# A change to a kernel

A Trainium2 kernel in Tile for eight cores. Each change is traced through the code before it is run; then its result is given, and at the end why.

## The inputs

From the reference program:

~~~python
D_MODEL = 1024
BATCH = 1
SEQ = 4096
DEPTH = 1
N_META = 16
LRU_WIDTH = 1024
LRU_HEADS = 8
LRU_BLOCK = LRU_WIDTH // LRU_HEADS
CONV_WIDTH = 4
LRU_C = 8.0
RET_HEADS = 8
RET_QK_DIM = 64
RET_V_DIM = 128
RET_QK_WIDTH = RET_HEADS * RET_QK_DIM
RET_WIDTH = RET_HEADS * RET_V_DIM
CHUNK = 128
ROPE_BASE = 10000.0
MIX_WIDTH = LRU_WIDTH + RET_WIDTH
SPLIT_SIZES = (LRU_WIDTH, LRU_WIDTH, RET_QK_WIDTH, RET_QK_WIDTH, RET_WIDTH, RET_WIDTH)
IN_WIDTH = sum(SPLIT_SIZES)
EPS = 1e-6
kernel_name = 'hymba_style_rglru_retention_hybrid'
_first_inputs = setup_float32
_narrow_inputs = setup_float32
~~~

The reference program's inputs, by name, type and shape, before any split over the cores:

~~~text
x: bfloat16 [1, 4096, 1024]
meta_tokens: bfloat16 [16, 1024]
norm_gain: bfloat16 [1, 1024]
w_in: bfloat16 [1, 1024, 5120]
conv_w: bfloat16 [1, 4, 1024]
conv_b: bfloat16 [1, 1024]
w_rg: bfloat16 [1, 8, 128, 128]
b_rg: bfloat16 [1, 1024]
w_ig: bfloat16 [1, 8, 128, 128]
b_ig: bfloat16 [1, 1024]
lru_lambda: bfloat16 [1, 1024]
ret_norm_gain: bfloat16 [1, 1024]
w_out: bfloat16 [1, 2048, 1024]
final_norm_gain: bfloat16 [1024]
~~~

## The kernel

This version passes the check below. Parts that the changes do not touch are left out, as marked.

~~~python
import numpy as np
import ml_dtypes
import concourse.bass as bass
import concourse.tile as tile
from concourse import mybir
from concourse.kernels.custom_comms.operand import get_peer_info
from concourse.libnrt import PhysicalAddress, logical_to_physical_core_id
F32 = mybir.dt.float32
BF = mybir.dt.bfloat16
ACT = mybir.ActivationFunctionType
ALU = mybir.AluOpType
GROUPS = [list(range(8))]
NT = 528
PRE = 16
EPS = 1e-6
SET_EXP = "exp_and_others"
SET_LN = "natural_log_exp_and_others"
SET_SQRT = "sqrt_and_others"
SET_SILU = "silu_and_others"
C_LX, C_LG, C_Q, C_K, C_V, C_RG = 0, 1024, 2048, 2560, 3072, 4096
def input_shard_spec():
    return {}
def _tables():
# ... lines 24 to 32 left out
    mask = np.where(i[None, None, None, :] >= i[:, None, None, None], kin[:, :, :, None], 0.0)
# ... lines 34 to 48 left out
    cf = np.zeros((8, 128, 251), np.float32)
    for r in range(8):
        w = np.zeros((128, 4, 7))
        for j in range(7):
            if j < r:
                w[:, :, j] = np.exp(512.0 * (r - j) * logg)[head_pj]
        cf[r, :, 0:32] = kdec.reshape(128, 32)
        cf[r, :, 32:60] = w.reshape(128, 28)
        m = (np.arange(7) < r).astype(np.float32)
        cf[r, :, 60:67] = m * (np.arange(7) > 0)
        cf[r, :, 67:74] = (1 - m) * (np.arange(7) > 0)
        cf[r, :, 74:81] = m
        f = 1.0 if r == 0 else 0.0
        cf[r, :, 81] = f
        cf[r, :, 82] = 1 - f
        dec = np.exp((271.0 - np.arange(16))[:, None] * logg[None, :]) / 8.0 * f
        cf[r, :16, 83:91] = dec
        cf[r, :, 91:123] = epsk.reshape(128, 32)
        cf[r, :, 123:251] = (p[:, None] // 8) == (p[None, :] // 8)
    wd = np.zeros((8, 128, 28, 128), np.float32)
    wd[:, np.arange(128), :, np.arange(128)] = cf[:, :, 32:60].transpose(1, 0, 2)
    return cb, cs, cf, wd.astype(ml_dtypes.bfloat16)
def _peer0(arm):
    base = arm.logical - arm.logical % 8
    return PhysicalAddress.from_phys(
        logical_to_physical_core_id(base, arm.node_id_4), node_id=arm.node_id_4
    )
def kernel(tc: tile.TileContext, ins: dict, outs: list) -> None:
    nc = tc.nc
    PE, DVE, SC, PL, SP = nc.tensor, nc.vector, nc.scalar, nc.gpsimd, nc.sync
# ... lines 79 to 83 left out
    d_wd = nc.inline_tensor(twd, name="tab_wd")
    d_cf = nc.inline_tensor(tf, name="tab_f")
    from contextlib import ExitStack
    with ExitStack() as es:
        cst = es.enter_context(tc.sbuf_pool(name="cst", bufs=1))
        wp = es.enter_context(tc.sbuf_pool(name="wp", bufs=6))
        big = es.enter_context(tc.sbuf_pool(name="big", bufs=1))
        drp = es.enter_context(tc.tile_pool(name="drp", bufs=1, space=bass.MemoryType.DRAM))
        ps1 = es.enter_context(ExitStack())
        psA = ps1.enter_context(tc.psum_pool(name="psA", bufs=2))
        psB = ps1.enter_context(tc.psum_pool(name="psB", bufs=4))
        pid = SP.partition_id()
        cb = cst.tile([128, 4096], BF, name="cb")
        ident = cst.tile([128, 128], BF, name="ident")
        maskb = cb[:].rearrange("p (n j a c) -> p n a j c", n=4, j=4, a=2)
        cs = cst.tile([128, 2, NT], BF, name="cs")
        cf = cst.tile([128, 251], F32, name="cf")
        kdec = cf[:, 0:32].rearrange("p (n h) -> p n h", n=4)
        wU = cf[:, 32:60]
        mA, nA, mH = cf[:, 60:67], cf[:, 67:74], cf[:, 74:81]
        flg, nflg = cf[:, 81:82], cf[:, 82:83]
        mdec = cf[:16, 83:91]
        rowsum = cf[:, 123:251]
        epsk = cf[:, 91:123].rearrange("p (n h) -> p n h", n=4)
        xs = big.tile([128, 4, 1024], BF, name="xs")
        fg = cst.tile([128, 1024], BF, name="fg")
        wd = big.tile([128, 28, 128], BF, name="wd")
        with tc.sbuf_pool(name="st", bufs=1) as st:
            warm = st.tile([128, 512], BF, name="warm")
            DVE.memset(warm[:], 0.0)
            wps = psB.tile([128, 512], F32, name="wps", tag="B")
            for n in range(16):
                PE.matmul(wps[:], warm[:, 0:128], warm[:], start=True, stop=True)
            vrowN = st.tile([8, 128], BF, name="vrowN")
            vrowA = st.tile([72, 128], BF, name="vrowA")
            xp = st.tile([128, 128], BF, name="xp")
            mt = st.tile([128, 128], BF, name="mt")
            def vload(eng, dst, nm):
                eng.dma_start(out=dst, in_=ins[nm][0, :].rearrange("(t c) -> t c", c=128))
            def load_x(eng, reg, c):
                eng.dma_start(out=xs[:, c, :], in_=x[0, bass.ds(reg * 512 + c * 128, 128), :])
            SC.dma_start(out=ident[:], in_=d_cb[:, 0:128])
            vload(SC, vrowN[:], "norm_gain")
            pid_a = SC.partition_id()
            load_x(SP, pid, 0)
            load_x(SC, pid_a, 2)
            load_x(SP, pid, 1)
            load_x(SC, pid_a, 3)
            SC.preload_act_table_set(SET_LN)
            SP.dma_start(
                out=xp[:],
                in_=x[0, bass.ds(((pid + 7) % 8) * 512 + 496, 16), :].rearrange("t (b c) -> (t b) c", c=128),
            )
            SP.dma_start(out=cf[:], in_=d_cf[bass.ds(pid, 1), :, :].rearrange("o p f -> p (o f)"))
            PL.dma_start(out=mt[:], in_=meta[:, :].rearrange("t (b c) -> (t b) c", c=128))
            PL.dma_start(out=vrowA[0:32, :], in_=ins["conv_w"][0].rearrange("k (t c) -> (k t) c", c=128))
            for n, nm in enumerate(["conv_b", "b_rg", "b_ig", "lru_lambda", "ret_norm_gain"]):
                vload(PL, vrowA[32 + n * 8 : 40 + n * 8, :], nm)
            PL.dma_start(out=fg[:], in_=ins["final_norm_gain"][:].unsqueeze(0).to_broadcast([128, 1024]))
            def load_w(col, name, parts=1):
                t = wp.tile([128, 8, 512], BF, name=name, tag="w")
                n = 512 // parts
                for b in range(parts):
                    SP.dma_start(
                        out=t[:, :, b * n : (b + 1) * n],
                        in_=w_in[0, :, col + b * n : col + (b + 1) * n].rearrange("(k p) c -> p k c", p=128),
                    )
                return t
            w_lx = [load_w(C_LX, "wlx0", 2)]
            w_k = load_w(C_K, "wk")
            wg = big.tile([128, 2, 8, 128], BF, name="wg")
            SP.dma_start(out=wg[:, 0], in_=ins["w_rg"][0].rearrange("h i j -> i h j"))
            SP.dma_start(out=wg[:, 1], in_=ins["w_ig"][0].rearrange("h i j -> i h j"))
            w_lx.append(load_w(C_LX + 512, "wlx1"))
            SP.dma_start(out=cs[:], in_=d_cs[bass.ds(pid, 1)].rearrange("o p a t -> p (o a) t"))
            w_v = [load_w(C_V + 512 * i, f"wv{i}") for i in range(2)]
            w_q = load_w(C_Q, "wq")
            SP.dma_start(out=cb[:], in_=d_cb[:, 128:4224])
            SP.dma_start(out=wd[:], in_=d_wd[bass.ds(pid, 1)].rearrange("o p i c -> p (o i) c"))
            w_lg = [load_w(C_LG + 512 * i, f"wlg{i}") for i in range(2)]
            w_rg = [load_w(C_RG + 512 * i, f"wrg{i}") for i in range(2)]
            w_o = []
            for e in range(2):
                for hf in range(2):
                    t = wp.tile([128, 8, 512], BF, name=f"wo{e}{hf}", tag="w")
                    SP.dma_start(
                        out=t[:],
                        in_=w_out[0, e * 1024 : (e + 1) * 1024, hf * 512 : (hf + 1) * 512].rearrange(
                            "(k p) c -> p k c", p=128
                        ),
                    )
                    w_o.append(t)
            vec = cst.tile([128, 10, 8], F32, name="vec")
            cw = [vec[:, n, :] for n in range(4)]
            convb, lam, rgain, gain = vec[:, 4, :], vec[:, 7, :], vec[:, 8, :], vec[:, 9, :]
            hb = cst.tile([128, 2, 8], F32, name="hb")
            uT = big.tile([128, 8, NT], BF, name="uT")
            xpre = st.tile([128, 128], BF, name="xpre")
            ss = st.tile([128, 5], F32, name="ss")
            rs = st.tile([128, 5], F32, name="rs")
            def sumsq(c, eng):
                src, w = (xs[:, c], 1024) if c < 4 else (xpre[:], 128)
                junk = st.tile([128, 1024], BF, name=f"junk{eng}")
                if eng == 0:
                    SC.activation(junk[:, 0:w], src, ACT.Square, accum_out=ss[:, c : c + 1])
                else:
                    DVE.scalar_tensor_tensor(
                        junk[:, 0:w], src, 1.0, src, ALU.mult, ALU.mult, accum_out=ss[:, c : c + 1]
                    )
            def rstd(c0, c1, src=None):
                SC.activation(
                    rs[:, c0:c1], ss[:, c0:c1] if src is None else src, ACT.Ln, scale=1.0 / 1024, bias=EPS
                )
                SC.activation(rs[:, c0:c1], rs[:, c0:c1], ACT.Exp, scale=-0.5)
            def warmup(n):
                for _ in range(n):
                    PE.matmul(wps[:], warm[:, 0:128], warm[:], start=True, stop=True)
            tps = {}
            def norm_x(c):
                xn = st.tile([128, 1024], BF, name="xn", tag="xn", bufs=2)
                DVE.tensor_scalar(xn[:], xs[:, c], rs[:, c : c + 1], None, ALU.mult)
                return xn
            def norm_t(c, xn, evac):
                tp = psB.tile([128, 8, 128], BF, name="tp", tag="B")
                for k in range(8):
                    PE.transpose(tp[:, k, :], xn[:, k * 128 : (k + 1) * 128], ident[:])
                if c < 3:
                    warmup(2)
                c0 = PRE + c * 128
                DVE.tensor_tensor(
                    uT[:, 0:5, c0 : c0 + 128],
                    tp[:, 0:5, :],
                    gain[:, 0:5].unsqueeze(2).to_broadcast([128, 5, 128]),
                    ALU.mult,
                )
                tps[c] = tp
                if evac:
                    norm_e(c)
            def norm_e(c):
                c0 = PRE + c * 128
                for k in range(5, 8):
                    SC.activation(uT[:, k, c0 : c0 + 128], tps[c][:, k, :], ACT.Copy, scale=gain[:, k : k + 1])
            order = tc.manual_schedule(engines={mybir.EngineType.Activation})
            order.__enter__()
            with tc.manual_schedule(engines={mybir.EngineType.DVE}):
                sumsq(0, 0)
                sumsq(1, 1)
                rstd(0, 2)
                vps = psB.tile([128, 80], BF, name="vps", tag="B")
                PE.transpose(vps[:, 0:8], vrowN[:], ident[:8, :8])
                xn0 = norm_x(0)
                xn1 = norm_x(1)
                DVE.tensor_copy(gain, vps[:, 0:8])
                norm_t(0, xn0, False)
                DVE.tensor_scalar(xpre[:], xp[:], nflg, None, ALU.mult)
                DVE.scalar_tensor_tensor(xpre[:], mt[:], flg, xpre[:], ALU.mult, ALU.add)
                sumsq(2, 0)
                sumsq(4, 0)
                rsp = psB.tile([128, 1], F32, name="rsp", tag="B")
                PE.matmul(rsp[:], rowsum, ss[:, 4:5], start=True, stop=True)
                norm_e(0)
                rstd(4, 5, rsp[:])
                norm_t(1, xn1, True)
                xnp = st.tile([128, 128], BF, name="xnp")
                DVE.tensor_scalar(xnp[:], xpre[:], rs[:, 4:5], None, ALU.mult)
                tpp = psB.tile([128, 128], BF, name="tpp", tag="B")
                PE.transpose(tpp[:], xnp[:], ident[:])
                sumsq(3, 1)
                DVE.tensor_tensor(
                    uT[:, :, 0:PRE],
                    tpp[:].rearrange("p (t b) -> p b t", b=8),
                    gain.unsqueeze(2).to_broadcast([128, 8, PRE]),
                    ALU.mult,
                )
                rstd(2, 4)
                xn2 = norm_x(2)
                xn3 = norm_x(3)
                norm_t(2, xn2, True)
                norm_t(3, xn3, True)
            if True:
                vps2 = psB.tile([128, 72], BF, name="vps2", tag="B")
                PE.transpose(vps2[:], vrowA[:], ident[:72, :72])
                DVE.tensor_copy(vec[:, 0:9, :].rearrange("p a t -> p (a t)"), vps2[:])
                DVE.tensor_scalar(hb[:], vec[:, 5:7, :], 0.5, None, ALU.mult)
                c4 = cst.tile([128, 8], F32, name="c4")
                nc4 = cst.tile([128, 8], F32, name="nc4")
                sp1 = st.tile([128, 4, 8], F32, name="sp1")
                al, e1, ln1, w1 = [sp1[:, n, :] for n in range(4)]
                DVE.tensor_scalar(al, lam, -1.0, None, ALU.mult)
                DVE.tensor_tensor(al, al, lam, ALU.max)
                SC.activation(e1, al, ACT.Exp, scale=-1.0)
                SC.activation(ln1, e1, ACT.Ln, bias=1.0)
                DVE.tensor_scalar(w1, e1, 1.0, -1.0, ALU.add, ALU.add)
                DVE.tensor_scalar(w1, w1, 1e-30, None, ALU.add)
                DVE.tensor_scalar(ln1, ln1, 1e-30, None, ALU.add)
                DVE.reciprocal(w1, w1)
                DVE.tensor_tensor(ln1, ln1, w1, ALU.mult)
                DVE.tensor_tensor(ln1, ln1, e1, ALU.mult)
                DVE.tensor_scalar(al, lam, -1.0, 0.0, ALU.mult, ALU.max)
                DVE.tensor_tensor(ln1, ln1, al, ALU.add)
                DVE.tensor_scalar(c4[:], ln1, 4.0, None, ALU.mult)
                DVE.tensor_scalar(nc4[:], ln1, -4.0, None, ALU.mult)
                SC.preload_act_table_set(SET_EXP)
        kT = big.tile([128, 4, NT], BF, name="kT")
        qT = big.tile([128, 4, 512], BF, name="qT")
        vv = [big.tile([128, 1024], BF, name=f"v{c}") for c in range(4)]
        vm = big.tile([16, 1024], BF, name="vm")
        kt = [big.tile([128, 512], BF, name=f"kt{c}") for c in range(4)]
        ktm = big.tile([16, 512], BF, name="ktm")
        Tc = [big.tile([128, 4, 128], BF, name=f"Tc{c}") for c in range(4)]
        Sall = big.tile([128, 8, 512], BF, name="Sall")
        Sloc = big.tile([128, 512], BF, name="Sloc")
        Ub = [big.tile([128, 4, 128], BF, name=f"Ub{c}") for c in range(4)]
        Lall = big.tile([128, 8, 16], F32, name="Lall")
        Lloc = big.tile([128, 8, 2], F32, name="Lloc")
        hin = big.tile([128, 8], F32, name="hin")
        h15 = big.tile([128, 8], F32, name="h15")
        lq = es.enter_context(tc.sbuf_pool(name="lq", bufs=1))
        a_all = lq.tile([128, 8, NT], F32, name="a_all", tag="at")
        a_t = [a_all[:, j, :] for j in range(8)]
        ti = [lq.tile([128, NT], BF, name=f"ti{j}") for j in range(8)]
        xc = [lq.tile([128, NT], BF, name=f"xc{j}") for j in range(8)]
        b2 = [lq.tile([128, NT], BF, name=f"b2{j}") for j in range(8)]
        hy = [t[:, 0:512] for t in xc]
        lg = [t[:, 0:512] for t in b2]
        with tc.sbuf_pool(name="lru", bufs=1) as lp:
            swp = lp.tile([128, 4, NT], BF, name="swp")
            sums = lp.tile([128, 8], F32, name="sums")
            spre = lp.tile([128, 8], F32, name="spre")
            def half2(t):
                return t.rearrange("p (a n) -> p a n", a=2)
            def proj2(w, j, a_outer=False):
                ps = psA.tile([128, 2, 512], F32, name="ps2", tag="A")
                ka = [(k, a) for k in range(8) for a in range(2)]
                if a_outer:
                    ka.sort(key=lambda t: t[1])
                for k, a in ka:
                    if True:
                        PE.matmul(
                            ps[:, a, 0:264],
                            w[:, k, j * 128 : (j + 1) * 128],
                            uT[:, k, a * 264 : (a + 1) * 264],
                            start=k == 0,
                            stop=k == 7,
                        )
                return ps[:, :, 0:264]
            def lru_front(j):
                ps = proj2(w_lx[j // 4], j % 4, j < 2)
                lx = lp.tile([128, 3 + NT], BF, name="lx", tag="lx", bufs=2)
                DVE.memset(lx[:, 0:3], 0.0)
                SC.activation(half2(lx[:, 3 : 3 + NT]), ps, ACT.Copy)
                cv = [lp.tile([128, NT], BF, name=f"cv{n}", bufs=2 if n == 3 else 1) for n in range(4)]
                DVE.tensor_scalar(cv[0][:], lx[:, 0:NT], cw[0][:, j : j + 1], None, ALU.mult)
                DVE.tensor_scalar(
                    cv[3][:], lx[:, 3 : 3 + NT], cw[3][:, j : j + 1], convb[:, j : j + 1], ALU.mult, ALU.add
                )
                for n in (2, 1):
                    DVE.tensor_scalar(cv[n][:], lx[:, n : n + NT], cw[n][:, j : j + 1], None, ALU.mult)
                DVE.tensor_tensor(cv[3][:], cv[3][:], cv[2][:], ALU.add)
                DVE.tensor_tensor(cv[1][:], cv[1][:], cv[0][:], ALU.add)
                DVE.tensor_tensor(xc[j][:], cv[3][:], cv[1][:], ALU.add)
            def lru_gates(j):
                gp = []
                for g in range(2):
                    ps = psA.tile([128, 2, 512], F32, name="ps2", tag="A")
# ... lines 349 to 357 left out
                tr = lp.tile([128, NT], F32, name="tr", tag="tr", bufs=2)
# ... lines 359 to 363 left out
                a2 = lp.tile([128, NT], F32, name="asq", tag="asq", bufs=2)
                PL.tensor_tensor(a2[:], a_t[j], a_t[j], ALU.mult)
                tl = lp.tile([128, NT], F32, name="tl", tag="tl", bufs=2)
# ... lines 367 to 370 left out
                PL.tensor_scalar(ti[j][:, 0:PRE], ti[j][:, 0:PRE], flg, None, ALU.mult)
            def rope(t, c0, n, j0):
                t = t[:, j0 : j0 + 2]
                sw = swp[:, j0 : j0 + 2, 0:n]
                for b in range(4):
                    s = b ^ 1
                    PL.dma_start(out=sw[b * 32 : b * 32 + 32], in_=t[s * 32 : s * 32 + 32])
                co = cs[:, 0:1, c0 : c0 + n].to_broadcast([128, 2, n])
                si = cs[:, 1:2, c0 : c0 + n].to_broadcast([128, 2, n])
                DVE.tensor_tensor(t, t, co, ALU.mult)
                DVE.tensor_tensor(sw, sw, si, ALU.mult)
                DVE.tensor_tensor(t, t, sw, ALU.add)
            def k_proj(j):
                ps = proj2(w_k, j)
                SC.activation(half2(kT[:, j, :]), ps, ACT.Copy)
            def v_proj(c):
                for a in range(2):
                    ps = psB.tile([128, 512], F32, name="psv1", tag="B")
                    for k in range(8):
                        PE.matmul(
                            ps[:],
                            uT[:, k, PRE + c * 128 : PRE + (c + 1) * 128],
                            w_v[a][:, k, :],
                            start=k == 0,
                            stop=k == 7,
                        )
                    SC.activation(vv[c][:, a * 512 : (a + 1) * 512], ps[:], ACT.Copy)
            def v_meta():
                psm = psB.tile([128, 8, 16], F32, name="psm", tag="B")
# ... lines 400 to 408 left out
                vmT = lp.tile([128, 8, 16], BF, name="vmT")
                DVE.tensor_copy(vmT[:], psm[:])
                psv = psB.tile([16, 8, 128], BF, name="psv", tag="B")
# ... lines 412 to 414 left out
            def k_tok(c):
                n = 128 if c < 4 else 16
                c0 = PRE + c * 128 if c < 4 else 0
                pk = psB.tile([128, 4, 128], BF, name="pk", tag="B")
# ... lines 419 to 428 left out
            def kv_step(c):
                if c == 0:
                    kvps.append(psB.tile([128, 4, 128], F32, name="pkv", tag="B"))
# ... lines 432 to 449 left out
            def q_proj(j):
                ps = psB.tile([128, 512], F32, name="psq", tag="B")
                for k in range(8):
                    PE.matmul(ps[:], w_q[:, k, j * 128 : (j + 1) * 128], uT[:, k, PRE:NT], start=k == 0, stop=k == 7)
                SC.activation(qT[:, j, :], ps[:], ACT.Copy)
            def u_state():
                ps = psB.tile([128, 4, 128], F32, name="pU", tag="B")
# ... lines 457 to 504 left out
            with tc.collective(replica_groups=GROUPS, shared_outs=[Sall[:]], sems=1) as cc:
                inc = cc.remote_dma_broadcast_einops(Sall[:], Sloc[:], remote_sem=cc.sems[0], repeat="R p f -> S p R f")
                cc.wait_inc(cc.sems[0], inc, acquire=[Sall[:]])
            q_proj(0)
            lru_gates(7)
# ... lines 510 to 514 left out
            for j in range(8):
                SC.activation(b2[j][:], b2[j][:], ACT.Sqrt, scale=0.25)
                DVE.tensor_tensor(ti[j][:], b2[j][:], ti[j][:], ALU.mult)
                hs = lp.tile([128, NT], F32, name="hs", tag="tl", bufs=2)
# ... lines 519 to 528 left out
            with tc.collective(replica_groups=GROUPS, shared_outs=[Lall[:]], sems=1) as cc:
                inc = cc.remote_dma_broadcast_einops(
                    Lall[:], Lloc[:].rearrange("p t a -> p (t a)"), remote_sem=cc.sems[0], repeat="R p f -> S p R f"
                )
                cc.wait_inc(cc.sems[0], inc, acquire=[Lall[:]])
        SC.preload_act_table_set(SET_SILU)
        def gate(t, w2, j):
            ps = psB.tile([128, 512], F32, name="psg", tag="B")
# ... lines 537 to 547 left out
        gath = [drp.tile([8, 128, 1024], BF, name=f"gath{c}") for c in range(2)]
        land = lq.tile([128, 8448], BF, name="land", tag="at")
        land3 = land[:, 0:8192].rearrange("p (r f) -> p r f", r=8)
        land2 = [wp.tile([128, 8, 512], BF, name=f"land2{a}", tag="w") for a in range(2)]
        with tc.sbuf_pool(name="op", bufs=2) as op:
            on_, yr, pss = {}, {}, {}
            rgt = op.tile([128, 8, 512], BF, name="rgt", bufs=1)
            rg = [rgt[:, j, :] for j in range(8)]
            def lru_tail():
                d0 = op.tile([128, 8, 7], F32, name="d0", bufs=1)
                d1 = op.tile([128, 8, 7], F32, name="d1", bufs=1)
                Lv = Lall[:, 0:7, :].rearrange("p r (t a) -> p t r a", a=2)
                def bc(v):
                    return v.unsqueeze(1).to_broadcast([128, 8, 7])
# ... lines 562 to 564 left out
                d2 = op.tile([128, 8, 7], F32, name="d2", bufs=1)
# ... lines 566 to 572 left out
                )
                DVE.tensor_tensor(hin[:], d2[:, :, 6], h15[:], ALU.add)
                for j in range(8):
                    DVE.tensor_tensor_scan(
                        hy[j], a_t[j][:, PRE:NT], ti[j][:, PRE:NT], hin[:, j : j + 1], ALU.mult, ALU.add
                    )
                    (DVE if j % 2 else PL).tensor_tensor(hy[j], hy[j], lg[j], ALU.mult)
            def att_s(c):
                pS = psA.tile([128, 2, 4, 128], F32, name="pS", tag="A")
                for h in range(8):
                    j, hh = h // 2, h % 2
                    PE.matmul(
                        pS[:, hh, j, :],
                        kT[hh * 64 : hh * 64 + 64, j, PRE + c * 128 : PRE + (c + 1) * 128],
                        qT[hh * 64 : hh * 64 + 64, j, c * 128 : (c + 1) * 128],
                        start=True,
                        stop=True,
                    )
                sm = op.tile([128, 2, 4, 128], BF, name="sm")
                for hh in range(2):
                    DVE.tensor_tensor(
                        sm[:, hh], pS[:, hh], maskb[:, c, hh], ALU.mult
                    )
                return sm
            def att_o(c, sm):
                pO = psA.tile([128, 2, 4, 128], F32, name="pO", tag="A")
                for h in range(8):
                    j, hh = h // 2, h % 2
                    PE.matmul(
                        pO[:, hh, j, :],
                        sm[:, hh, j, :],
                        vv[c][:, h * 128 : (h + 1) * 128],
                        start=j == 0,
                        stop=False,
                        skip_group_check=True,
                    )
                for h in range(8):
                    j, hh = h // 2, h % 2
                    PE.matmul(
                        pO[:, hh, j, :],
                        qT[hh * 64 : hh * 64 + 64, j, c * 128 : (c + 1) * 128],
                        Ub[c][hh * 64 : hh * 64 + 64, j, :],
                        start=False,
                        stop=True,
                        skip_group_check=True,
                    )
                bs = op.tile([128, 8, 6], F32, name="bs")
                mv = op.tile([128, 8, 2], F32, name="mv")
                rsd = op.tile([128, 2, 8], F32, name="rsd")
                for h in range(8):
                    DVE.bn_stats(bs[:, h, :], pO[:, h % 2, h // 2, :])
                for h in range(8):
                    DVE.bn_aggr(mv[:, h, :], bs[:, h, :])
                DVE.tensor_tensor(rsd[:, 0, :], mv[:, :, 1], epsk[:, c, :], ALU.add)
                SC.activation(rsd[:, 0, :], rsd[:, 0, :], ACT.Ln)
                SC.activation(rsd[:, 0, :], rsd[:, 0, :], ACT.Exp, scale=-0.5)
                DVE.scalar_tensor_tensor(rsd[:, 1, :], mv[:, :, 0], -1.0, rsd[:, 0, :], ALU.mult, ALU.mult)
                on = op.tile([128, 8, 128], BF, name="on")
                for h in range(8):
                    if h % 4:
                        SC.activation(
                            on[:, h, :],
                            pO[:, h % 2, h // 2, :],
                            ACT.Identity,
                            scale=rsd[:, 0, h : h + 1],
                            bias=rsd[:, 1, h : h + 1],
                        )
                    else:
                        DVE.tensor_scalar(
                            on[:, h, :],
                            pO[:, h % 2, h // 2, :],
                            rsd[:, 0, h : h + 1],
                            rsd[:, 1, h : h + 1],
                            ALU.mult,
                            ALU.add,
                        )
                on_[c] = on
            def att_t(c):
                pT = psB.tile([128, 8, 128], BF, name="pT", tag="B")
                for h in range(8):
                    PE.transpose(pT[:, h, :], on_[c][:, h, :], ident[:])
                y = op.tile([128, 8, 128], BF, name="yr")
                DVE.tensor_tensor(y[:], pT[:], rgt[:, :, c * 128 : (c + 1) * 128], ALU.mult)
                yr[c] = y
            def out_l(c):
                pss[c] = []
                for a in range(2):
                    ps = psB.tile([128, 512], F32, name="psO", tag="B")
                    for e in range(8):
                        PE.matmul(
                            ps[:], hy[e][:, c * 128 : (c + 1) * 128], w_o[a][:, e, :], start=e == 0, stop=False,
                            skip_group_check=True,
                        )
                    pss[c].append(ps)
            def out_r(c):
                hr = op.tile([128, 2, 512], F32, name="hr")
                hg = op.tile([128, 512], F32, name="hg", bufs=1)
                oo = op.tile([128, 512], BF, name="oo", bufs=1)
                sq = op.tile([128, 6], F32, name="sq")
                of = op.tile([128, 2, 512], BF, name="of")
                fg2 = fg[:].rearrange("p (a n) -> p a n", a=2)
                parts = [(0, 0, 512), (1, 0, 512)] if c < 3 else [(0, 0, 512), (1, 0, 256), (1, 256, 256)]
                for i, (a, n0, n) in enumerate(parts):
                    sl = slice(n0, n0 + n)
                    for e in range(8):
                        PE.matmul(
                            pss[c][a][:, sl], yr[c][:, e, :], w_o[2 + a][:, e, sl], start=False, stop=e == 7,
                            skip_group_check=True,
                        )
                    DVE.tensor_tensor(
                        hr[:, a, sl], pss[c][a][:, sl], xs[:, c, a * 512 + n0 : a * 512 + n0 + n], ALU.add
                    )
                    SC.activation(oo[:, sl], hr[:, a, sl], ACT.Square, accum_out=sq[:, i : i + 1])
                    if i == 0:
                        (PL if c < 3 else DVE).tensor_tensor(hg[:], hr[:, 0], fg2[:, 0], ALU.mult)
                    else:
                        DVE.tensor_tensor(sq[:, 3 + i : 4 + i], sq[:, i : i + 1], sq[:, 0:1] if i == 1 else sq[:, 4:5], ALU.add)
                tot = sq[:, 2 + len(parts) : 3 + len(parts)]
                SC.activation(sq[:, 3:4], tot, ACT.Ln, scale=1.0 / 1024, bias=EPS)
                SC.activation(sq[:, 3:4], sq[:, 3:4], ACT.Exp, scale=-0.5)
                DVE.scalar_tensor_tensor(of[:, 1], hr[:, 1], sq[:, 3:4], fg2[:, 1], ALU.mult, ALU.mult)
                SC.activation(of[:, 0], hg[:], ACT.Copy, scale=sq[:, 3:4])
                send(c, of)
            def send(c, of):
                rows = out[0].rearrange("(r n p) f -> r n p f", r=8, n=4)[:, c]
                full = of[:].rearrange("p a n -> p (a n)")
                if c < 2:
                    pieces = [(lambda r: gath[c][r], full, gath[c], rows[1:8], gath[c][1:8])]
                elif c == 2:
                    pieces = [
                        (
                            (lambda r, a=a: land2[a][:, r, :]),
                            of[:, a],
                            land2[a],
                            rows[1:8, :, a * 512 : (a + 1) * 512].rearrange("r p f -> p r f"),
                            land2[a][:, 1:8, :],
                        )
                        for a in range(2)
                    ]
                else:
                    pieces = [
                        ((lambda r: land3[:, r, :]), full, land, rows[1:8].rearrange("r p f -> p r f"), land3[:, 1:8, :])
                    ]
                for arm in tc.SwitchCoreId([mybir.EngineType.Pool, mybir.EngineType.SP], n=256):
                    rank = arm.logical % 8
                    if rank:
                        peer = get_peer_info(arm.pa, _peer0(arm))
                        for dst, src, _, _, _ in pieces:
                            cc[0].remote_dma(
                                dst(rank),
                                src,
                                remote_sem=cc[0].sems[c],
                                pid=peer.peer_pid,
                                routing_id=peer.peer_routing_id,
                                dma_engine_mask=_first8(peer.peer_dma_mask),
                            )
                    else:
                        lands = [t[:] for _, _, t, _, _ in pieces]
                        cc[0].wait_entry_barrier(synchronizes=lands)
                        cc[0].wait_inc(cc[0].sems[c], 7 * 8 * len(pieces), acquire=lands)
                        SP.dma_start(out=rows[0], in_=full)
                        for _, _, _, dst, src in pieces:
                            SP.dma_start(out=dst, in_=src)
            cc = [None]
            def exchange(outs_):
                ctx = tc.collective(replica_groups=GROUPS, shared_outs=outs_, sems=4)
                cc[0] = ctx.__enter__()
                return ctx
            sm = {}
            for j in range(8):
                gate(lg, w_lg, j)
            u_state()
            lru_tail()
            for j in range(4):
                gate(rg, w_rg, j)
            sm[0] = att_s(0)
            gate(rg, w_rg, 4)
            gate(rg, w_rg, 5)
            gate(rg, w_rg, 6)
            gate(rg, w_rg, 7)
            SC.preload_act_table_set(SET_LN)
            att_o(0, sm[0])
            sm[1] = att_s(1)
            out_l(0)
            att_o(1, sm[1])
            att_t(0)
            ctx = exchange([g[:] for g in gath] + [land2[0][:], land2[1][:], land[:]])
            out_r(0)
            sm[2] = att_s(2)
            out_l(1)
            att_o(2, sm[2])
            att_t(1)
            out_r(1)
            sm[3] = att_s(3)
            out_l(2)
            att_o(3, sm[3])
            att_t(2)
            out_r(2)
            out_l(3)
            att_t(3)
            out_r(3)
            ctx.__exit__(None, None, None)
            order.__exit__(None, None, None)
def _first8(mask):
    bits = [b for b in range(16) if mask >> b & 1][-8:]
    return sum(1 << b for b in bits)
~~~

## The check

Each version is built for the chip and then run in the instruction-level simulator with its race detector on. The run must end, and the outputs must be finite and agree with the reference within bounds. A version can fail by a data race, a semaphore race, a deadlock, NaN or inf, wrong values, a read of memory that it has not written, or a refusal by the build. The simulator fills memory that was never written with NaN and refuses most reads of bytes that still belong to an earlier tile. Tile gives a tile its slot at its first write; tiles of one tag take their slots in the order in which the code first writes them, while other ready work may be reordered; a deadlock over slots is found when the kernel is built.

## Change 1, to the kernel above

~~~diff
--- before.py
+++ after.py
@@ -130,24 +130,27 @@
             load_x(SP, pid, 1)
             load_x(SC, pid_a, 3)
             SC.preload_act_table_set(SET_LN)
+            SP.dma_start(out=cf[:], in_=d_cf[bass.ds(pid, 1), :, :].rearrange("o p f -> p (o f)"))
             SP.dma_start(
                 out=xp[:],
                 in_=x[0, bass.ds(((pid + 7) % 8) * 512 + 496, 16), :].rearrange("t (b c) -> (t b) c", c=128),
             )
-            SP.dma_start(out=cf[:], in_=d_cf[bass.ds(pid, 1), :, :].rearrange("o p f -> p (o f)"))
             PL.dma_start(out=mt[:], in_=meta[:, :].rearrange("t (b c) -> (t b) c", c=128))
             PL.dma_start(out=vrowA[0:32, :], in_=ins["conv_w"][0].rearrange("k (t c) -> (k t) c", c=128))
             for n, nm in enumerate(["conv_b", "b_rg", "b_ig", "lru_lambda", "ret_norm_gain"]):
                 vload(PL, vrowA[32 + n * 8 : 40 + n * 8, :], nm)
             PL.dma_start(out=fg[:], in_=ins["final_norm_gain"][:].unsqueeze(0).to_broadcast([128, 1024]))
-            def load_w(col, name, parts=1):
-                t = wp.tile([128, 8, 512], BF, name=name, tag="w")
+            def put_w(t, col, parts=1):
                 n = 512 // parts
                 for b in range(parts):
                     SP.dma_start(
                         out=t[:, :, b * n : (b + 1) * n],
                         in_=w_in[0, :, col + b * n : col + (b + 1) * n].rearrange("(k p) c -> p k c", p=128),
                     )
+            def load_w(col, name, parts=1, hold=False):
+                t = wp.tile([128, 8, 512], BF, name=name, tag="w")
+                if not hold:
+                    put_w(t, col, parts)
                 return t
             w_lx = [load_w(C_LX, "wlx0", 2)]
             w_k = load_w(C_K, "wk")
@@ -157,10 +160,12 @@
             w_lx.append(load_w(C_LX + 512, "wlx1"))
             SP.dma_start(out=cs[:], in_=d_cs[bass.ds(pid, 1)].rearrange("o p a t -> p (o a) t"))
             w_v = [load_w(C_V + 512 * i, f"wv{i}") for i in range(2)]
-            w_q = load_w(C_Q, "wq")
+            w_q = load_w(C_Q, "wq", hold=True)
+            w_lg = [load_w(C_LG, "wlg0")]
+            put_w(w_q, C_Q)
             SP.dma_start(out=cb[:], in_=d_cb[:, 128:4224])
             SP.dma_start(out=wd[:], in_=d_wd[bass.ds(pid, 1)].rearrange("o p i c -> p (o i) c"))
-            w_lg = [load_w(C_LG + 512 * i, f"wlg{i}") for i in range(2)]
+            w_lg.append(load_w(C_LG + 512, "wlg1"))
             w_rg = [load_w(C_RG + 512 * i, f"wrg{i}") for i in range(2)]
             w_o = []
             for e in range(2):
@@ -198,31 +203,25 @@
             def warmup(n):
                 for _ in range(n):
                     PE.matmul(wps[:], warm[:, 0:128], warm[:], start=True, stop=True)
-            tps = {}
             def norm_x(c):
                 xn = st.tile([128, 1024], BF, name="xn", tag="xn", bufs=2)
                 DVE.tensor_scalar(xn[:], xs[:, c], rs[:, c : c + 1], None, ALU.mult)
                 return xn
-            def norm_t(c, xn, evac):
+            def norm_t(c, xn, nk):
                 tp = psB.tile([128, 8, 128], BF, name="tp", tag="B")
                 for k in range(8):
                     PE.transpose(tp[:, k, :], xn[:, k * 128 : (k + 1) * 128], ident[:])
-                if c < 3:
-                    warmup(2)
+                if c == 0:
+                    warmup(1)
                 c0 = PRE + c * 128
                 DVE.tensor_tensor(
-                    uT[:, 0:5, c0 : c0 + 128],
-                    tp[:, 0:5, :],
-                    gain[:, 0:5].unsqueeze(2).to_broadcast([128, 5, 128]),
+                    uT[:, 0:nk, c0 : c0 + 128],
+                    tp[:, 0:nk, :],
+                    gain[:, 0:nk].unsqueeze(2).to_broadcast([128, nk, 128]),
                     ALU.mult,
                 )
-                tps[c] = tp
-                if evac:
-                    norm_e(c)
-            def norm_e(c):
-                c0 = PRE + c * 128
-                for k in range(5, 8):
-                    SC.activation(uT[:, k, c0 : c0 + 128], tps[c][:, k, :], ACT.Copy, scale=gain[:, k : k + 1])
+                for k in range(nk, 8):
+                    SC.activation(uT[:, k, c0 : c0 + 128], tp[:, k, :], ACT.Copy, scale=gain[:, k : k + 1])
             order = tc.manual_schedule(engines={mybir.EngineType.Activation})
             order.__enter__()
             with tc.manual_schedule(engines={mybir.EngineType.DVE}):
@@ -234,21 +233,20 @@
                 xn0 = norm_x(0)
                 xn1 = norm_x(1)
                 DVE.tensor_copy(gain, vps[:, 0:8])
-                norm_t(0, xn0, False)
                 DVE.tensor_scalar(xpre[:], xp[:], nflg, None, ALU.mult)
                 DVE.scalar_tensor_tensor(xpre[:], mt[:], flg, xpre[:], ALU.mult, ALU.add)
                 sumsq(2, 0)
                 sumsq(4, 0)
+                norm_t(0, xn0, 8)
+                xnp = st.tile([128, 128], BF, name="xnp")
+                tpp = psB.tile([128, 128], BF, name="tpp", tag="B")
                 rsp = psB.tile([128, 1], F32, name="rsp", tag="B")
                 PE.matmul(rsp[:], rowsum, ss[:, 4:5], start=True, stop=True)
-                norm_e(0)
                 rstd(4, 5, rsp[:])
-                norm_t(1, xn1, True)
-                xnp = st.tile([128, 128], BF, name="xnp")
                 DVE.tensor_scalar(xnp[:], xpre[:], rs[:, 4:5], None, ALU.mult)
-                tpp = psB.tile([128, 128], BF, name="tpp", tag="B")
+                norm_t(1, xn1, 8)
                 PE.transpose(tpp[:], xnp[:], ident[:])
-                sumsq(3, 1)
+                sumsq(3, 0)
                 DVE.tensor_tensor(
                     uT[:, :, 0:PRE],
                     tpp[:].rearrange("p (t b) -> p b t", b=8),
@@ -258,8 +256,8 @@
                 rstd(2, 4)
                 xn2 = norm_x(2)
                 xn3 = norm_x(3)
-                norm_t(2, xn2, True)
-                norm_t(3, xn3, True)
+                norm_t(2, xn2, 5)
+                norm_t(3, xn3, 5)
             if True:
                 vps2 = psB.tile([128, 72], BF, name="vps2", tag="B")
                 PE.transpose(vps2[:], vrowA[:], ident[:72, :72])
@@ -654,13 +652,17 @@
                 y = op.tile([128, 8, 128], BF, name="yr")
                 DVE.tensor_tensor(y[:], pT[:], rgt[:, :, c * 128 : (c + 1) * 128], ALU.mult)
                 yr[c] = y
-            def out_l(c):
-                pss[c] = []
-                for a in range(2):
-                    ps = psB.tile([128, 512], F32, name="psO", tag="B")
+            def out_l(c, a):
+                pss.setdefault(c, [])
+                for n0, n in [(0, 512)] if c < 3 or a == 0 else [(0, 256), (256, 256)]:
+                    ps = psB.tile([128, n], F32, name="psO", tag="B")
                     for e in range(8):
                         PE.matmul(
-                            ps[:], hy[e][:, c * 128 : (c + 1) * 128], w_o[a][:, e, :], start=e == 0, stop=False,
+                            ps[:],
+                            hy[e][:, c * 128 : (c + 1) * 128],
+                            w_o[a][:, e, n0 : n0 + n],
+                            start=e == 0,
+                            stop=False,
                             skip_group_check=True,
                         )
                     pss[c].append(ps)
@@ -676,11 +678,11 @@
                     sl = slice(n0, n0 + n)
                     for e in range(8):
                         PE.matmul(
-                            pss[c][a][:, sl], yr[c][:, e, :], w_o[2 + a][:, e, sl], start=False, stop=e == 7,
+                            pss[c][i][:], yr[c][:, e, :], w_o[2 + a][:, e, sl], start=False, stop=e == 7,
                             skip_group_check=True,
                         )
                     DVE.tensor_tensor(
-                        hr[:, a, sl], pss[c][a][:, sl], xs[:, c, a * 512 + n0 : a * 512 + n0 + n], ALU.add
+                        hr[:, a, sl], pss[c][i][:], xs[:, c, a * 512 + n0 : a * 512 + n0 + n], ALU.add
                     )
                     SC.activation(oo[:, sl], hr[:, a, sl], ACT.Square, accum_out=sq[:, i : i + 1])
                     if i == 0:
@@ -696,46 +698,61 @@
             def send(c, of):
                 rows = out[0].rearrange("(r n p) f -> r n p f", r=8, n=4)[:, c]
                 full = of[:].rearrange("p a n -> p (a n)")
+                engs = {r: 8 if r < 4 else 4 for r in range(1, 8)}
+                every = tuple(range(1, 8))
                 if c < 2:
-                    pieces = [(lambda r: gath[c][r], full, gath[c], rows[1:8], gath[c][1:8])]
+                    pieces = [(every, c, (lambda r: gath[c][r]), full, gath[c], lambda a, b: (rows[a:b], gath[c][a:b]))]
                 elif c == 2:
                     pieces = [
                         (
+                            every,
+                            2,
                             (lambda r, a=a: land2[a][:, r, :]),
                             of[:, a],
                             land2[a],
-                            rows[1:8, :, a * 512 : (a + 1) * 512].rearrange("r p f -> p r f"),
-                            land2[a][:, 1:8, :],
+                            lambda s, e, a=a: (
+                                rows[s:e, :, a * 512 : (a + 1) * 512].rearrange("r p f -> p r f"),
+                                land2[a][:, s:e, :],
+                            ),
                         )
                         for a in range(2)
                     ]
                 else:
                     pieces = [
-                        ((lambda r: land3[:, r, :]), full, land, rows[1:8].rearrange("r p f -> p r f"), land3[:, 1:8, :])
+                        (
+                            g,
+                            3 + i,
+                            (lambda r: land3[:, r, :]),
+                            full,
+                            land,
+                            lambda s, e: (rows[s:e].rearrange("r p f -> p r f"), land3[:, s:e, :]),
+                        )
+                        for i, g in enumerate(((1, 2, 3), (4, 5, 6, 7)))
                     ]
                 for arm in tc.SwitchCoreId([mybir.EngineType.Pool, mybir.EngineType.SP], n=256):
                     rank = arm.logical % 8
                     if rank:
                         peer = get_peer_info(arm.pa, _peer0(arm))
-                        for dst, src, _, _, _ in pieces:
-                            cc[0].remote_dma(
-                                dst(rank),
-                                src,
-                                remote_sem=cc[0].sems[c],
-                                pid=peer.peer_pid,
-                                routing_id=peer.peer_routing_id,
-                                dma_engine_mask=_first8(peer.peer_dma_mask),
-                            )
+                        for group, sem, dst, src, _, _ in pieces:
+                            if rank in group:
+                                cc[0].remote_dma(
+                                    dst(rank),
+                                    src,
+                                    remote_sem=cc[0].sems[sem],
+                                    pid=peer.peer_pid,
+                                    routing_id=peer.peer_routing_id,
+                                    dma_engine_mask=_engines(rank, peer.peer_dma_mask),
+                                )
                     else:
-                        lands = [t[:] for _, _, t, _, _ in pieces]
-                        cc[0].wait_entry_barrier(synchronizes=lands)
-                        cc[0].wait_inc(cc[0].sems[c], 7 * 8 * len(pieces), acquire=lands)
+                        cc[0].wait_entry_barrier(synchronizes=[t[:] for _, _, _, _, t, _ in pieces])
                         SP.dma_start(out=rows[0], in_=full)
-                        for _, _, _, dst, src in pieces:
+                        for group, sem, _, _, t, mv in pieces:
+                            cc[0].wait_inc(cc[0].sems[sem], sum(engs[r] for r in group), acquire=[t[:]])
+                            dst, src = mv(group[0], group[-1] + 1)
                             SP.dma_start(out=dst, in_=src)
             cc = [None]
             def exchange(outs_):
-                ctx = tc.collective(replica_groups=GROUPS, shared_outs=outs_, sems=4)
+                ctx = tc.collective(replica_groups=GROUPS, shared_outs=outs_, sems=5)
                 cc[0] = ctx.__enter__()
                 return ctx
             sm = {}
@@ -753,26 +770,29 @@
             SC.preload_act_table_set(SET_LN)
             att_o(0, sm[0])
             sm[1] = att_s(1)
-            out_l(0)
+            out_l(0, 0)
+            out_l(0, 1)
+            att_t(0)
             att_o(1, sm[1])
-            att_t(0)
             ctx = exchange([g[:] for g in gath] + [land2[0][:], land2[1][:], land[:]])
             out_r(0)
-            sm[2] = att_s(2)
-            out_l(1)
-            att_o(2, sm[2])
-            att_t(1)
-            out_r(1)
-            sm[3] = att_s(3)
-            out_l(2)
-            att_o(3, sm[3])
-            att_t(2)
-            out_r(2)
-            out_l(3)
+            for c in (1, 2):
+                sm[c + 1] = att_s(c + 1)
+                out_l(c, 0)
+                att_t(c)
+                out_l(c, 1)
+                att_o(c + 1, sm[c + 1])
+                out_r(c)
+            out_l(3, 0)
             att_t(3)
+            out_l(3, 1)
             out_r(3)
             ctx.__exit__(None, None, None)
             order.__exit__(None, None, None)
-def _first8(mask):
-    bits = [b for b in range(16) if mask >> b & 1][-8:]
-    return sum(1 << b for b in bits)
+def _engines(rank, mask):
+    bits = [b for b in range(16) if mask >> b & 1]
+    if rank < 4:
+        want = bits[:8] if rank % 2 == 0 else bits[-8:]
+    else:
+        want = bits[:4] if rank % 2 == 0 else bits[-4:]
+    return sum(1 << b for b in want)
~~~

### Trace

1. The hunks in order.
 - The `cf` load moves ahead of the `xp` load on SP.
 - `load_w` is split into `put_w` plus `hold`.
 - `wlg0` is written before `wq` (tag "w", 6 slots), and `wq` before `cb` and `wd`.
 - `norm_t` takes `nk`, `norm_e` goes, and there is less `warmup`.
 - The prologue is reordered: `tpp`, `rsp`, `xnp`, and `sumsq(3)` on ScalarE.
 - `out_l(c, a)` allocates `psO` per piece, three for c=3, and `out_r` indexes `pss[c][i]`.
 - `send` gets groups, a semaphore index per piece, a wait per piece, and 8 or 4 engines by rank; `sems=5`.
 - The tail order changes, and `_engines` replaces `_first8`.

2. `cf` and `xp`: different tiles, each still written before any reader in the code. Nothing waits on their relative order.

3. Tag "w": does writing `wlg0` early block a slot? First writes run wlx0, wk, wlx1, wv0, wv1, wlg0 (six slots), then wq as the seventh. `wq` waits for a release, for example that of wlx0 once the `w_lx[0]` projections are done. Those read `uT` and `wlx0`, and neither comes from a DMA queued behind `wq` on SP: `uT` comes from `xs`, `xp`, `mt` and `cf`, all issued earlier. `cs`, `wg`, `wk`, `wlx1` and `wv` are also ahead. Behind it are `cb` (read at `maskb`) and `wd`, together with later weights. The printed readers of `cb` come late; `wd`'s reader is not printed. Sixteen tiles pass through in all; land2 0 and 1 are numbers 15 and 16 and need ten releases, wlx0 to wrg1, while the four `wo` tiles keep the rest. No cycle appears here.

4. `nk=8`: `uT[:, 0:8, c0:c0+128]`, `tp[:, 0:8, :]` and `gain` broadcast to [128, 8, 128] agree in shape, and the loop `range(8, 8)` is empty. For nk=5, ScalarE covers k=5..7. `tensor_copy(gain, vps[:, 0:8])` stands ahead on DVE. One PSUM input only, so the operand rule for VectorE holds.

5. psB in the prologue, 4 slots. First writes: wps, vps, tp0, rsp, tp1, tpp, tp2, tp3. `tpp` is declared before `rsp` but written after tp1. tp1 needs one release: `wps` ends with `warmup(1)` in `norm_t(0)`, and `vps` ends at the `gain` copy. tpp takes the other. tp2 and tp3 follow evacuations of tp0 and rsp, which finish at the first `tensor_tensor` and at `rstd(4, 5, rsp[:])`. The DVE order puts `xnp` (needs `rs[:, 4:5]`) before the tp1 evacuation. ScalarE order is sumsq 0, rstd(0,2), sumsq 2, sumsq 4, rstd(4,5), and sumsq 4 needs only `xpre`, earlier on DVE. No loop.

6. `sumsq(3, 0)` runs before `rstd(2, 4)`, so `ss[:, 2:4]` is written. `junk0` has one slot and its users are all in the fixed ScalarE order. `xn2` reuses the slot of `xn0` after its transposes; this closes too.

7. `out_l` and `out_r`: for c=0..2, `pss[c]` has two tiles of 512 and parts i=0,1 match. For c=3, a=0 gives one tile of 512 and a=1 gives two of 256; parts (0,0,512), (1,0,256), (1,256,256) use i=0,1,2. Widths match `w_o[2 + a][:, e, sl]`. Each tile owns its bank, so one `start` cannot clear another's written bits, a hazard the Trainium skill's PSUM page describes per bank and quadrant.

8. psB in the tail: c=3 needs psO, pT, psO, psO, four slots. Earlier `pss[2]` is freed by `out_r(2)`, which comes before in code order and depends on none of these. `att_o` uses psA. `on` has two slots: on2 in `att_o(2)` follows `att_t(0)`. `yr` has two: yr2 needs only `out_r(0)`. No deadlock.

9. Engine counts: `engs` is 8 for ranks 1..3 and 4 for ranks 4..7. `_engines` picks 8 bits for rank below 4, else 4, from a mask which the old code already relied on for 8 bits. The sum over 1..7 is 24 + 16 = 40. The old constant was 56 per piece, so 40 is consistent with the new masks.

10. c=0 and c=1: one piece each, sem 0 and sem 1, wait 40 of a total of 40. Every increment is needed, so the wait implies all seven senders.

11. c=3: pieces (1,2,3) on sem 3 and (4..7) on sem 4. Waits are 24 of 24 and 16 of 16. `mv(1, 4)` reads land3 rows 1..3 and `mv(4, 8)` rows 4..7, which are disjoint. Highest index 4 fits `sems=5`. Both pieces name `land` in the barrier list; nothing printed forbids a repeat.

12. c=2: can the first wait be satisfied without all of land2[0]? Both tuples carry `every, 2`, so both use `sems[2]`. A sender issues piece a=0 and then a=1, each with `remote_sem=cc[0].sems[sem]`. In total 80 increments go to one semaphore. Rank 0 runs `wait_inc(sems[2], 40, acquire=[land2[0][:]])`, then the SP DMA out of `land2[0][:, 1:8, :]`, then another wait of 40 for land2[1]. Before the change one wait took 7 * 8 * 2 = 112, the complete total, ahead of both reads.

13. By numbers: ranks 1, 2 and 3 finish both pieces, giving 3 * 16 = 48. The first wait of 40 passes with ranks 4..7 at zero. Then `land2[0][:, 4:8, :]` is read while their remote writes may still be arriving. Does anything order a=0 of every sender before a=1 of any? Seven cores issue independently inside their own arms; the entry barrier only orders the start. The strongly ordered semaphore write orders increments within one DMA engine, not between cores. The Trainium skill's DMA page warns of just this: two DMAs in flight sharing one semaphore let a later DMA's engine completions fill the count for the earlier one. Nothing closes this.

14. `SP.dma_start(out=rows[0], in_=full)` now precedes the waits. It reads `of` and writes rows no other piece writes, so it is harmless. Left-out bodies (`gate`, `u_state`, `lru_tail` and others) are not needed for the finding.

15. Weighing: weight slots, PSUM tiles, group sums and chunk 3's split semaphores all hold. Chunk 2 keeps one semaphore for two pieces but now waits for half of its total before reading the first. Different increments can meet that wait, whatever the schedule of one run. The consequence is also an unordered read of land2[0] against remote writes, but the ambiguous wait precedes the read. The forecast is a report of a semaphore race at the first `sems[2]` wait, with a data race on land2[0] as the alternative.

Verdict before the run: it fails with a semaphore race (chance of passing: 10 in 100).

### Result

The version failed with a semaphore race.

~~~text
concourse.bass_interp.WorkerRaceCondition: Worker process crashed during simulation: 1 (exit code 1)
Worker 1 raised bass_rust.SemaphoreRace: SP (I-15384) waits for semaphore $105 collective_4_88 >= 40, which can be met by core 7 (I-2575) (incremented it to 4), core 7 (I-2576) (incremented it to 8), core 1 (I-2587) (incremented it to 16), core 1 (I-2588) (incremented it to 24), core 3 (I-2591) (incremented it to 32), core 3 (I-2592) (incremented it to 40) and also by core 3 (I-2591) (incremented it to 32), core 3 (I-2592) (incremented it to 40), core 2 (I-2589) (incremented it to 48), core 2 (I-2590) (incremented it to 56), core 4 (I-2577) (incremented it to 60), core 4 (I-2578) (incremented  [cut]
~~~

## Trying a fix

Steps 12 and 13 found it. The message's wait for `>= 40` on semaphore `$105` is met by pairs from cores 7, 1 and 3 (8 + 16 + 16), or by other sets; the list is cut. Each half of chunk 2 needs its own `sems` index, keeping the split waits.

~~~diff
--- before.py
+++ after.py
@@ -707,5 +707,5 @@
                         (
                             every,
-                            2,
+                            2 + a,
                             (lambda r, a=a: land2[a][:, r, :]),
                             of[:, a],
@@ -722,5 +722,5 @@
                         (
                             g,
-                            3 + i,
+                            4 + i,
                             (lambda r: land3[:, r, :]),
                             full,
@@ -753,5 +753,5 @@
             cc = [None]
             def exchange(outs_):
-                ctx = tc.collective(replica_groups=GROUPS, shared_outs=outs_, sems=5)
+                ctx = tc.collective(replica_groups=GROUPS, shared_outs=outs_, sems=6)
                 cc[0] = ctx.__enter__()
                 return ctx
~~~

Each half of chunk 2 now gains 24 + 16 = 40 on its own semaphore, so its wait needs every sender. Chunk 3 moves to indices 4 and 5 with totals 24 and 16, and `sems=6` covers them. The new risks are one more semaphore and a fault in chunk 3 hidden so far, where both waits acquire the whole of `land`; its rows are disjoint, so a pass is expected. Chance of passing: 86 in 100.

The patched version passed the check.

The run confirms that separate semaphores for the halves of chunk 2 end the report, and that no second fault shows in chunk 3, whose two waits both acquire `land`; the patched version was not run on a chip. The patch cures the fault and keeps the wait per piece and the early copy of `land2[0]`, at the price of a sixth semaphore. One wait for 80 before both copies would also do, but gives up that split.

## Why change 1 failed

A count proves that a buffer has landed only if no other set of increments can reach it first. Pieces that share a semaphore, with a wait per piece that counts only part of its total, are safe only when the later piece's increments are ordered after the earlier wait, or after the increments which that wait counts. Nothing orders the pushes of different senders so here, and a wait per piece needs a semaphore per piece. The message bears this out, and the Trainium skill's DMA page has the same rule for DMAs in flight that share a semaphore. Before change 1, one announcement of `7 * 8 * len(pieces)` = 112 covered the whole total.

On a chip the harm is real, though not run: core 2's rows may not have landed when `land2[0][:, 1:8, :]` is copied out.

The trace in hindsight. The forecast of change 1 was right, and by the right cause: steps 12 and 13 decide the case and hold in that, and the message's increments of 4 and 8 bear out step 9.

One detail of step 12 is false: rank 0 does not run `wait_inc` as a wait. The call only declares a count, and the later SP read of `land2[0]` waits, which is why the message names an SP instruction.

The unordered read of `land2[0]` that step 15 gives as the alternative has the same root, and the patched version removes it too.

To carry over. When one wait for the whole total is split into a wait per piece, check that each piece's count is the full total of its own semaphore, or that every increment it leaves out is ordered after the wait or after the increments it counts. Without that order, later pushes of some senders can stand in for missing first pushes of others.
